# Buffer used for the token activations in the nested overflow path of the expert layer

A Trainium2 kernel in Tile, reviewed for correctness before it was run.

## The reference

~~~python
import jax, jax.numpy as jnp
from jax import lax
import numpy as np
import math
D_MODEL = 1024
BATCH = 1
SEQ = 256
DEPTH = 1
A_HEADS = 8
A_KV_HEADS = 2
A_HEAD_DIM = 64
IDX_HEADS = 8
IDX_DIM = 64
TOPK_MAX = 256
B_HEADS = 8
B_HEAD_DIM = 64
A_WIDTH = A_HEADS * A_HEAD_DIM
B_WIDTH = B_HEADS * B_HEAD_DIM
MIX_WIDTH = A_WIDTH + B_WIDTH
A_KV_WIDTH = A_KV_HEADS * A_HEAD_DIM
IDX_Q_WIDTH = IDX_HEADS * IDX_DIM
IN_SPLITS = (A_WIDTH, A_KV_WIDTH, A_KV_WIDTH, IDX_Q_WIDTH, IDX_DIM, IDX_HEADS,
             B_WIDTH, B_WIDTH, B_WIDTH, B_HEADS)
IN_COLS = sum(IN_SPLITS)
Q_BLOCK = 128
N_GROUPS = 4
EXPERTS_PER_GROUP = 8
N_EXPERTS = N_GROUPS * EXPERTS_PER_GROUP
TOPK_EXPERT = 2
D_FF_EXPERT = D_MODEL // 4
N_MOD = 6
EPS = 1e-6
def rms_norm(x, g):
    xf = x.astype(jnp.float32)
    y = xf * lax.rsqrt(jnp.mean(xf * xf, axis=-1, keepdims=True) + EPS)
    return (y * g.astype(jnp.float32)).astype(x.dtype)
def alibi_slopes(n):
    return jnp.exp2(-8.0 * jnp.arange(1, n + 1, dtype=jnp.float32) / n)
def to_blocks(a, nb):
    return jnp.moveaxis(a.reshape(a.shape[0], nb, Q_BLOCK, *a.shape[2:]), 1, 0)
def dsa_attention(q, k, v, iq, ik, iw):
    bsz, L = q.shape[0], q.shape[1]
    n_top = min(TOPK_MAX, L // 4)
    nb = L // Q_BLOCK
    rep = A_HEADS // A_KV_HEADS
    slopes = alibi_slopes(A_HEADS).reshape(A_KV_HEADS, rep)
    scale = A_HEAD_DIM ** -0.5
    kpos = jnp.arange(L)
    ikf = ik.astype(jnp.float32)
    def block(args):
        qb, iqb, iwb, t0 = args
        tpos = t0 + jnp.arange(Q_BLOCK)
        dots = jnp.einsum('bqhd,bsd->bqhs', iqb.astype(jnp.float32), ikf)
        score = jnp.einsum('bqh,bqhs->bqs', iwb.astype(jnp.float32), jax.nn.relu(dots))
        causal = kpos[None, :] <= tpos[:, None]
        score = jnp.where(causal[None], score, -jnp.inf)
        _, idx = lax.top_k(score, n_top)
        valid = idx <= tpos[None, :, None]
        ksel = jax.vmap(lambda kb, ib: kb[ib])(k, idx)
        vsel = jax.vmap(lambda vb, ib: vb[ib])(v, idx)
        qg = qb.reshape(bsz, Q_BLOCK, A_KV_HEADS, rep, A_HEAD_DIM)
        logits = jnp.einsum('bqgrd,bqkgd->bqgrk', qg, ksel).astype(jnp.float32) * scale
        dist = (tpos[None, :, None] - idx).astype(jnp.float32)
        logits = logits - slopes[None, None, :, :, None] * dist[:, :, None, None, :]
        logits = jnp.where(valid[:, :, None, None, :], logits, -jnp.inf)
        p = jax.nn.softmax(logits, axis=-1).astype(v.dtype)
        o = jnp.einsum('bqgrk,bqkgd->bqgrd', p, vsel)
        return o.reshape(bsz, Q_BLOCK, A_WIDTH)
    out = lax.map(block, (to_blocks(q, nb), to_blocks(iq, nb), to_blocks(iw, nb),
                          jnp.arange(nb, dtype=jnp.int32) * Q_BLOCK))
    return jnp.moveaxis(out, 0, 1).reshape(bsz, L, A_WIDTH)
def forgetting_attention(q, k, v, log_f):
    bsz, L = q.shape[0], q.shape[1]
    nb = L // Q_BLOCK
    scale = B_HEAD_DIM ** -0.5
    cum = jnp.cumsum(log_f, axis=1)
    cum_k = jnp.transpose(cum, (0, 2, 1))
    kpos = jnp.arange(L)
    def block(args):
        qb, cb, t0 = args
        tpos = t0 + jnp.arange(Q_BLOCK)
        logits = jnp.einsum('bqhd,bshd->bhqs', qb, k).astype(jnp.float32) * scale
        logits = logits + jnp.transpose(cb, (0, 2, 1))[..., None] - cum_k[:, :, None, :]
        causal = kpos[None, :] <= tpos[:, None]
        logits = jnp.where(causal[None, None], logits, -jnp.inf)
        p = jax.nn.softmax(logits, axis=-1).astype(v.dtype)
        o = jnp.einsum('bhqs,bshd->bqhd', p, v)
        return o.reshape(bsz, Q_BLOCK, B_WIDTH)
    out = lax.map(block, (to_blocks(q, nb), to_blocks(cum, nb),
                          jnp.arange(nb, dtype=jnp.int32) * Q_BLOCK))
    return jnp.moveaxis(out, 0, 1).reshape(bsz, L, B_WIDTH)
def hybrid_mixer(h, w_in, b_forget, g_out_a, g_out_b, w_out):
    bsz, L, _ = h.shape
    proj = h @ w_in
    (aq, ak, av, iq, ik, iw, bq, bk, bv, bf) = jnp.split(
        proj, list(np.cumsum(IN_SPLITS)[:-1]), axis=-1)
    oa = dsa_attention(aq.reshape(bsz, L, A_HEADS, A_HEAD_DIM),
                       ak.reshape(bsz, L, A_KV_HEADS, A_HEAD_DIM),
                       av.reshape(bsz, L, A_KV_HEADS, A_HEAD_DIM),
                       iq.reshape(bsz, L, IDX_HEADS, IDX_DIM), ik, iw)
    log_f = jax.nn.log_sigmoid(bf.astype(jnp.float32) + b_forget.astype(jnp.float32))
    ob = forgetting_attention(bq.reshape(bsz, L, B_HEADS, B_HEAD_DIM),
                              bk.reshape(bsz, L, B_HEADS, B_HEAD_DIM),
                              bv.reshape(bsz, L, B_HEADS, B_HEAD_DIM), log_f)
    o = jnp.concatenate([rms_norm(oa, g_out_a), rms_norm(ob, g_out_b)], axis=-1)
    return o @ w_out
def hierarchical_moe(h, w_group, b_group, w_router, b_router, w_gate, w_up, w_down):
    bsz, L, d = h.shape
    t = h.reshape(-1, d)
    g_logits = (t @ w_group).astype(jnp.float32) + b_group.astype(jnp.float32)
    g_prob = jax.nn.softmax(g_logits, axis=-1)
    g_sel = jnp.argmax(g_logits, axis=-1)
    p_group = jnp.take_along_axis(g_prob, g_sel[:, None], axis=1)[:, 0]
    e_all = jnp.einsum('nd,gde->nge', t, w_router).astype(jnp.float32) + b_router.astype(jnp.float32)
    e_logits = jnp.take_along_axis(e_all, g_sel[:, None, None], axis=1)[:, 0]
    top_v, top_i = lax.top_k(e_logits, TOPK_EXPERT)
    w_top = jax.nn.softmax(top_v, axis=-1) * p_group[:, None]
    eid = g_sel[:, None] * EXPERTS_PER_GROUP + top_i
    comb = jnp.sum(jax.nn.one_hot(eid, N_EXPERTS, dtype=jnp.float32) * w_top[..., None], axis=1)
    hg = jnp.einsum('nd,edf->nef', t, w_gate)
    hu = jnp.einsum('nd,edf->nef', t, w_up)
    a = jax.nn.silu(hg) * hu * comb[:, :, None].astype(h.dtype)
    y = jnp.einsum('nef,efd->nd', a, w_down)
    return y.reshape(bsz, L, d)
def first_inputs(seed: int = 0) -> dict:
    key = jax.random.key(seed)
    ks = jax.random.split(key, 20)
    f32 = jnp.float32
    nrm = lambda k, shape, s: jax.random.normal(k, shape, f32) * s
    return {
        'x': nrm(ks[0], (BATCH, SEQ, D_MODEL), 1.0),
        'c': nrm(ks[1], (BATCH, D_MODEL), 1.0),
        'w_ada': nrm(ks[2], (DEPTH, D_MODEL, N_MOD * D_MODEL), 0.5 * D_MODEL ** -0.5),
        'b_ada': nrm(ks[3], (DEPTH, N_MOD * D_MODEL), 0.01),
        'g_mix': 1.0 + nrm(ks[4], (DEPTH, D_MODEL), 0.01),
        'w_in': nrm(ks[5], (DEPTH, D_MODEL, IN_COLS), D_MODEL ** -0.5),
        'b_forget': jax.random.uniform(ks[6], (DEPTH, B_HEADS), f32, 1.0, 4.0),
        'g_out_a': 1.0 + nrm(ks[7], (DEPTH, A_WIDTH), 0.01),
        'g_out_b': 1.0 + nrm(ks[8], (DEPTH, B_WIDTH), 0.01),
        'w_out': nrm(ks[9], (DEPTH, MIX_WIDTH, D_MODEL), MIX_WIDTH ** -0.5),
        'g_ffn': 1.0 + nrm(ks[10], (DEPTH, D_MODEL), 0.01),
        'w_group': nrm(ks[11], (DEPTH, D_MODEL, N_GROUPS), D_MODEL ** -0.5),
        'b_group': nrm(ks[12], (DEPTH, N_GROUPS), 0.01),
        'w_router': nrm(ks[13], (DEPTH, N_GROUPS, D_MODEL, EXPERTS_PER_GROUP), D_MODEL ** -0.5),
        'b_router': nrm(ks[14], (DEPTH, N_GROUPS, EXPERTS_PER_GROUP), 0.01),
        'w_gate': nrm(ks[15], (DEPTH, N_EXPERTS, D_MODEL, D_FF_EXPERT), D_MODEL ** -0.5),
        'w_up': nrm(ks[16], (DEPTH, N_EXPERTS, D_MODEL, D_FF_EXPERT), D_MODEL ** -0.5),
        'w_down': nrm(ks[17], (DEPTH, N_EXPERTS, D_FF_EXPERT, D_MODEL), D_FF_EXPERT ** -0.5),
        'g_final': 1.0 + nrm(ks[18], (D_MODEL,), 0.01),
    }
def first_block(x, c, w_ada, b_ada, g_mix, w_in, b_forget, g_out_a, g_out_b, w_out,
              g_ffn, w_group, b_group, w_router, b_router, w_gate, w_up, w_down, g_final):
    for l in range(DEPTH):
        mod = (jax.nn.silu(c) @ w_ada[l] + b_ada[l])[:, None, :]
        shift_m, scale_m, gate_m, shift_f, scale_f, gate_f = jnp.split(mod, N_MOD, axis=-1)
        h = rms_norm(x, g_mix[l]) * (1.0 + scale_m) + shift_m
        x = x + gate_m * hybrid_mixer(h, w_in[l], b_forget[l], g_out_a[l], g_out_b[l], w_out[l])
        h = rms_norm(x, g_ffn[l]) * (1.0 + scale_f) + shift_f
        x = x + gate_f * hierarchical_moe(h, w_group[l], b_group[l], w_router[l], b_router[l],
                                          w_gate[l], w_up[l], w_down[l])
    return rms_norm(x, g_final)
HG_HEADS = 4
HG_KDIM = 128
HG_VDIM = 128
HG_WIDTH = HG_HEADS * HG_KDIM
CHUNK = 32
LRU_WIDTH = 512
LRU_BLOCKS = 8
LRU_BLOCK_DIM = LRU_WIDTH // LRU_BLOCKS
CONV_WIDTH = 4
LRU_C = 8.0
D_MIX = HG_WIDTH + LRU_WIDTH
D_IN = 4 * HG_WIDTH + 2 * LRU_WIDTH
D_FF = -(-8 * D_MODEL // (3 * 256)) * 256
def rms_norm_2(x, w):
    xf = x.astype(jnp.float32)
    y = xf * lax.rsqrt(jnp.mean(xf * xf, axis=-1, keepdims=True) + EPS)
    return (y * w.astype(jnp.float32)).astype(x.dtype)
def hgrn2_mix(q, f_logit, i, g, lb, norm_w):
    B, S, _ = q.shape
    out_dtype = q.dtype
    qf = jax.nn.silu(q.astype(jnp.float32))
    f = lb + (1.0 - lb) * jax.nn.sigmoid(f_logit.astype(jnp.float32))
    log_f = jnp.log(f)
    k = 1.0 - f
    v = i.astype(jnp.float32)
    n_chunks = S // CHUNK
    def to_chunks(t, d):
        return t.reshape(B, n_chunks, CHUNK, HG_HEADS, d).transpose(1, 0, 3, 2, 4)
    qc, kc, gc, vc = to_chunks(qf, HG_KDIM), to_chunks(k, HG_KDIM), to_chunks(log_f, HG_KDIM), to_chunks(v, HG_VDIM)
    causal = jnp.tril(jnp.ones((CHUNK, CHUNK), dtype=bool))
    def step(state, xs):
        q_, k_, lg, v_ = xs
        b = jnp.cumsum(lg, axis=-2)
        b_last = b[..., -1:, :]
        q_dec = q_ * jnp.exp(b)
        k_dec = k_ * jnp.exp(-b)
        scores = jnp.where(causal, jnp.einsum('bhtk,bhsk->bhts', q_dec, k_dec), 0.0)
        o = jnp.einsum('bhts,bhsv->bhtv', scores, v_) + jnp.einsum('bhtk,bhkv->bhtv', q_dec, state)
        k_state = k_ * jnp.exp(b_last - b)
        new_state = jnp.exp(b_last)[..., 0, :, None] * state + jnp.einsum('bhsk,bhsv->bhkv', k_state, v_)
        return new_state, o
    state0 = jnp.zeros((B, HG_HEADS, HG_KDIM, HG_VDIM), jnp.float32)
    _, o = lax.scan(step, state0, (qc, kc, gc, vc))
    o = o.transpose(1, 0, 3, 2, 4).reshape(B, S, HG_HEADS, HG_VDIM)
    o = o * lax.rsqrt(jnp.mean(o * o, axis=-1, keepdims=True) + EPS) * norm_w.astype(jnp.float32)
    o = o * jax.nn.silu(g.astype(jnp.float32).reshape(B, S, HG_HEADS, HG_VDIM))
    return o.reshape(B, S, HG_WIDTH).astype(out_dtype)
def rglru_mix(xb, gate_b, conv_w, conv_b, wa, ba, wx, bx, a_param):
    B, S, W = xb.shape
    out_dtype = xb.dtype
    x_pad = jnp.pad(xb, ((0, 0), (CONV_WIDTH - 1, 0), (0, 0)))
    xc = conv_b + sum(x_pad[:, tap:tap + S] * conv_w[tap] for tap in range(CONV_WIDTH))
    xc = xc.astype(jnp.float32)
    xblk = xc.reshape(B, S, LRU_BLOCKS, LRU_BLOCK_DIM)
    r = jax.nn.sigmoid(jnp.einsum('bsnd,nde->bsne', xblk, wa.astype(jnp.float32)).reshape(B, S, W) + ba)
    ig = jax.nn.sigmoid(jnp.einsum('bsnd,nde->bsne', xblk, wx.astype(jnp.float32)).reshape(B, S, W) + bx)
    log_a = -LRU_C * r * jax.nn.softplus(-a_param.astype(jnp.float32))
    a = jnp.exp(log_a)
    b_in = jnp.sqrt(-jnp.expm1(2.0 * log_a)) * (ig * xc)
    def combine(lhs, rhs):
        a1, b1 = lhs
        a2, b2 = rhs
        return a1 * a2, a2 * b1 + b2
    _, h = lax.associative_scan(combine, (a, b_in), axis=1)
    y = h * jax.nn.gelu(gate_b.astype(jnp.float32), approximate=True)
    return y.astype(out_dtype)
def second_inputs(seed: int = 0) -> dict:
    key = jax.random.key(seed)
    ks = jax.random.split(key, 20)
    f32 = jnp.float32
    nrm = lambda k, shape, scale: (jax.random.normal(k, shape, f32) * scale)
    s_lru = jax.random.uniform(ks[12], (DEPTH, LRU_WIDTH), f32, 0.9, 0.999) ** (1.0 / LRU_C)
    return {
        'x': nrm(ks[0], (BATCH, SEQ, D_MODEL), 1.0),
        'mix_norm_w': 1.0 + nrm(ks[1], (DEPTH, D_MODEL), 0.02),
        'w_in': nrm(ks[2], (DEPTH, D_MODEL, D_IN), D_MODEL ** -0.5),
        'hg_lb': nrm(ks[3], (DEPTH + 1, HG_WIDTH), 0.5),
        'hg_norm_w': 1.0 + nrm(ks[4], (DEPTH, HG_VDIM), 0.02),
        'conv_w': nrm(ks[5], (DEPTH, CONV_WIDTH, LRU_WIDTH), CONV_WIDTH ** -0.5),
        'conv_b': nrm(ks[6], (DEPTH, LRU_WIDTH), 0.02),
        'lru_wa': nrm(ks[7], (DEPTH, LRU_BLOCKS, LRU_BLOCK_DIM, LRU_BLOCK_DIM), LRU_BLOCK_DIM ** -0.5),
        'lru_ba': nrm(ks[8], (DEPTH, LRU_WIDTH), 0.02),
        'lru_wx': nrm(ks[9], (DEPTH, LRU_BLOCKS, LRU_BLOCK_DIM, LRU_BLOCK_DIM), LRU_BLOCK_DIM ** -0.5),
        'lru_bx': nrm(ks[10], (DEPTH, LRU_WIDTH), 0.02),
        'lru_a': jnp.log(s_lru) - jnp.log1p(-s_lru),
        'w_out': nrm(ks[11], (DEPTH, D_MIX, D_MODEL), D_MIX ** -0.5),
        'ffn_norm_w': 1.0 + nrm(ks[13], (DEPTH, D_MODEL), 0.02),
        'w_gate_up': nrm(ks[14], (DEPTH, D_MODEL, 2 * D_FF), D_MODEL ** -0.5),
        'w_down': nrm(ks[15], (DEPTH, D_FF, D_MODEL), D_FF ** -0.5),
        'final_norm_w': 1.0 + nrm(ks[16], (D_MODEL,), 0.02),
    }
def second_block(x, mix_norm_w, w_in, hg_lb, hg_norm_w, conv_w, conv_b, lru_wa, lru_ba,
              lru_wx, lru_bx, lru_a, w_out, ffn_norm_w, w_gate_up, w_down, final_norm_w):
    lb_all = jnp.cumsum(jax.nn.softmax(hg_lb.astype(jnp.float32), axis=0), axis=0)
    h = x
    for l in range(DEPTH):
        xn = rms_norm_2(h, mix_norm_w[l])
        proj = jnp.einsum('bsd,de->bse', xn, w_in[l])
        q, f_logit, i_v, g, lru_x, lru_gate = jnp.split(
            proj, [HG_WIDTH, 2 * HG_WIDTH, 3 * HG_WIDTH, 4 * HG_WIDTH, 4 * HG_WIDTH + LRU_WIDTH], axis=-1)
        o_hg = hgrn2_mix(q, f_logit, i_v, g, lb_all[l], hg_norm_w[l])
        o_lru = rglru_mix(lru_x, lru_gate, conv_w[l], conv_b[l], lru_wa[l], lru_ba[l],
                          lru_wx[l], lru_bx[l], lru_a[l])
        mixed = jnp.concatenate([o_hg, o_lru], axis=-1)
        h = h + jnp.einsum('bse,ed->bsd', mixed, w_out[l])
        hn = rms_norm_2(h, ffn_norm_w[l])
        gate, up = jnp.split(jnp.einsum('bsd,df->bsf', hn, w_gate_up[l]), 2, axis=-1)
        h = h + jnp.einsum('bsf,fd->bsd', jax.nn.silu(gate) * up, w_down[l])
    return rms_norm_2(h, final_norm_w)
def setup_inputs(seed=0):
    out = dict(first_inputs(seed))
    for name, value in second_inputs(seed + 1).items():
        if name != "x":
            out[name + "_2"] = value
    return out
def reference(
    x, c, w_ada, b_ada, g_mix, w_in, b_forget, g_out_a, g_out_b, w_out, g_ffn, w_group, b_group,
    w_router, b_router, w_gate, w_up, w_down, g_final, mix_norm_w_2, w_in_2, hg_lb_2,
    hg_norm_w_2, conv_w_2, conv_b_2, lru_wa_2, lru_ba_2, lru_wx_2, lru_bx_2, lru_a_2, w_out_2,
    ffn_norm_w_2, w_gate_up_2, w_down_2, final_norm_w_2,
):
    x = first_block(
        x, c, w_ada, b_ada, g_mix, w_in, b_forget, g_out_a, g_out_b, w_out, g_ffn, w_group,
        b_group, w_router, b_router, w_gate, w_up, w_down, g_final,
    )
    return second_block(
        x, mix_norm_w_2, w_in_2, hg_lb_2, hg_norm_w_2, conv_w_2, conv_b_2, lru_wa_2, lru_ba_2,
        lru_wx_2, lru_bx_2, lru_a_2, w_out_2, ffn_norm_w_2, w_gate_up_2, w_down_2,
        final_norm_w_2,
    )
_drawn_inputs = setup_inputs
def setup_inputs(seed=0):
    import zlib
    import numpy as np
    out = dict(_drawn_inputs(seed))
    spreads = {}
    factors = {'g_mix': 2.753,
     'g_out_a': 8.0,
     'g_out_b': 8.0,
     'g_ffn': 7.174,
     'b_group': 8.0,
     'b_router': 8.0,
     'g_final': 15.637,
     'mix_norm_w_2': 3.579,
     'hg_norm_w_2': 24.143,
     'lru_ba_2': 55.975,
     'lru_bx_2': 40.81,
     'ffn_norm_w_2': 13.013,
     'final_norm_w_2': 7.468,
     'conv_b_2': 5.985}
    for name, (base, spread) in spreads.items():
        noise = np.random.default_rng([zlib.crc32(name.encode()), seed]).standard_normal(out[name].shape)
        drawn = base * np.exp(spread * noise) if base else spread * noise
        out[name] = __import__('jax').numpy.asarray(drawn.astype(out[name].dtype))
    for name, factor in factors.items():
        out[name] = (out[name] * factor).astype(out[name].dtype)
    return out
~~~

## The kernel before

This version deadlocked:

~~~text
DeadlockException: Deadlock detected!
Tile xg_2700 (needed by I-2696, BassTileConditionalBlock from kernel.py::1121) is waiting for a slot of tag 'xg' (without tag= or offset=, a tile's tag is its name) of pool 'm1' (bufs=2); only 1 of that tag's slots is held (by xg_2566), but this control-flow block can't start until as many are free as its body uses.
Tile ed_6901 (needed by I-6902, InstDMACopy from kernel.py::209) is waiting for a slot of tag 'raw3' of pool 'raw3' (bufs=5); all of that tag's slots are held by eg_2138, eg_2552, eg_2554, eg_2556, eu_2558.
If the tiles on a line above must be live at the same time, raise bufs= for their tag or give some of them another tag.
  line 1687, in kernel: with tile.TileContext(nc) as tc:
~~~

Parts that the change does not touch are left out, as marked.

~~~python
from contextlib import ExitStack
import concourse.bass as bass
import concourse.tile as tile
from concourse import mybir
from concourse._compat import with_exitstack
FT = mybir.dt.float32
FR = mybir.dt.float32r
BF = mybir.dt.bfloat16
I32 = mybir.dt.int32
AF = mybir.ActivationFunctionType
OP = mybir.AluOpType
AX = mybir.AxisListType
PSUM = bass.MemoryType.PSUM
T = 256
D = 1024
EPS = 1e-6
NEG = -(2.0 ** 100)
GONE = -3.0e38
SLOTS = 32
NEXP = 32
YF = 2
XGB = 2
RAW1 = 11
HALVES = ((0, 512), (512, 512))
LAST = ((0,512),(512,384),(896,128))
RING = [1, 1, 2, 2, 1, 1, 1, 1, 1, 2, 1, 1, 2, 2, 1, 1, 3, 3, 3, 3]
AGAIN = RING[:4] + [3] + RING[4:]
@with_exitstack
def tile_block(ctx: ExitStack, tc: tile.TileContext, A, out):
# ... lines 30 to 34 left out
    const = ctx.enter_context(tc.tile_pool(name="const", bufs=1))
    raw = ctx.enter_context(tc.tile_pool(name="raw", bufs=RAW1))
    ps = ctx.enter_context(tc.tile_pool(name="ps", bufs=8, space=PSUM))
    small = ctx.enter_context(tc.tile_pool(name="small", bufs=2))
    def bank(shape, name):
        return ps.tile(shape, FT, name=name, tag="bank")
    RAW = 2048
    trickle = []
    def load(name, shape, *src):
# ... lines 44 to 46 left out
        t = raw.tile([128, RAW], FT, name=name, tag="raw")
# ... lines 48 to 71 left out
    def split(src, name, n, eng=dve):
        hi = spl.tile([128, 1024], FR, name=name + "h", tag="hi")[:, :n]
        lo = spl.tile([128, 1024], FR, name=name + "l", tag="lo")[:, :n]
# ... lines 75 to 91 left out
    c8 = const.tile([128, 8], FT, name="c8")
    act.dma_start(c8, dram("c", 0, [[8, 128], [1, 8]]))
    bcol = const.tile([128, 6, 8], FT, name="bcol")
    act.dma_start(bcol, dram("b_ada", 0, [[8, 128], [D, 6], [1, 8]]))
    gcol = const.tile([128, 2, 8], FT, name="gcol")
# ... lines 97 to 103 left out
    WIN = 2896
    def win_load(c0, n):
        return [load_cols(f"win{c0}_{k}", "w_in", WIN, c0, n, 4 * k, 4) for k in range(2)]
    xt = const.tile([128, 2, D], FT, name="xt")
    modrow = const.tile([128, 2, D], FT, name="modrow")
# ... lines 109 to 111 left out
    raw2 = pr2.enter_context(tc.tile_pool(name="raw2", bufs=RING.count(2)))
    p1 = ExitStack()
    a1 = p1.enter_context(tc.tile_pool(name="a1", bufs=1, side="right"))
    spl = p1.enter_context(tc.tile_pool(name="spl1", bufs=3, side="right"))
    a0 = p1.enter_context(tc.tile_pool(name="a0", bufs=1, side="right"))
    iqT = a1.tile([128, 4, T], FT, name="iqT", tag="iq")
    bqT = a1.tile([128, 4, T], FT, name="bqT", tag="bq")
    hTh = raw2.tile([128, 8, T], FR, name="hTh", tag="raw2")
    hTl = raw2.tile([128, 8, T], FR, name="hTl", tag="raw2")
    bkv = raw2.tile([128, 2, 4, T], FT, name="bkv", tag="raw2")
    bkT, bv = bkv[:, 0], bkv[:, 1].rearrange("p a b -> p (a b)").rearrange("p (t n) -> p t n", t=2)
    aqk = raw2.tile([128, 8, T], FT, name="aqk", tag="raw2")
    aqT, akv, ikw, ikT = aqk[:, 0:4], aqk[:, 4:6], aqk[0:80, 6], aqk[:, 7]
    prob1 = raw2.tile([128, 8, T], FT, name="prob1", tag="raw2")
# ... lines 126 to 132 left out
    w_bf = const.tile([128, 8, 8], FT, name="w_bf")
    small_load(w_bf, dram("w_in", 2888, [[8 * WIN, 128], [WIN, 8], [1, 8]]))
    small_load(gcol[:, 1], dram("g_ffn", 0, [[8, 128], [1, 8]]))
    rows = a1.tile([64, 128], FT, name="rows")
    pool.memset(rows, 0.0)
    ROW = {}
# ... lines 139 to 147 left out
    cols = const.tile([128, 64], FT, name="cols")
    bfr = a1.tile([1, 8], FT, name="bfr")
    small_load(bfr, dram("b_forget", 0, [[8, 1], [1, 8]]))
    wst = a1.tile([128, 5, 64], FT, name="wst")
    small_load(wst[:, 0, 0:32], dram("w_group", 0, [[32, 128], [1, 32]]))
    small_load(wst[:, 1:5], dram("w_router", 0, [[64, 128], [8 * D, 4], [1, 64]]))
    rb = const.tile([36, 1], FT, name="rb")
# ... lines 155 to 164 left out
    COLS = {"bq": (1352, 512), "bk": (1864, 512), "bv": (2376, 512), "aq": (0, 512)}
# ... lines 166 to 183 left out
    ORDER = [[4 * q + c for c in range(4)] for q in range(NEXP // 4)]
    loads = [(e, k) for u in ORDER for k in "gud" for e in u]
    W, last = {}, []
    def load_experts(n):
        for _ in range(n):
# ... lines 189 to 196 left out
            t = pool_.tile([128, RAW], FT, name=f"e{k}", tag=tag)
# ... lines 198 to 210 left out
    def woa_load():
        for i in range(2):
            w = raw.tile([128, RAW], FT, name=f"woa{i}", tag="raw")
# ... lines 214 to 219 left out
    ident = const.tile([128, 128], FT, name="ident")
# ... lines 221 to 223 left out
    ident_b = const.tile([128, 128], BF, name="ident_b")
    dve.tensor_copy(ident_b, ident)
    ones = const.tile([128, 128], FT, name="ones")
    dve.memset(ones, 1.0)
    epsc = const.tile([128, 2], FT, name="epsc")
    dve.memset(epsc[:, 0:1], EPS)
    dve.memset(epsc[:, 1:2], EPS * EPS)
    selh = a1.tile([128, 2, 128], FT, name="selh")
# ... lines 232 to 234 left out
    dup = a1.tile([80, 128], FT, name="dup")
    for o in range(2):
        dve.tensor_copy(dup[:, 64 * o:64 * o + 64], ident[:80, 0:64])
    maskb = a1.tile([128, 128], BF, name="maskb")
# ... lines 239 to 241 left out
    negsel = a1.tile([128, 8, 128], BF, name="negsel")
# ... lines 243 to 246 left out
    dist = a1.tile([128, T], FT, name="dist", tag="fin", bufs=3)
    pool.iota(dist, pattern=[[1, T]], base=-128, channel_multiplier=-1,
              allow_small_or_imprecise_dtypes=True)
    ali = a1.tile([128, 8, T], BF, name="ali")
# ... lines 251 to 254 left out
    trib = const.tile([128, 128], BF, name="trib")
# ... lines 256 to 258 left out
    oneb = const.tile([128, 128], BF, name="oneb")
    pool.memset(oneb, 1.0)
    top2 = const.tile([128, 2, 8], FT, name="top2")
    pool.memset(top2, 3.0e38)
    rev = const.tile([128, 4], FT, name="rev")
    pool.iota(rev, pattern=[[-1, 4]], base=9, channel_multiplier=0,
              allow_small_or_imprecise_dtypes=True)
    sg = small.tile([128, 8], FT, name="sg")
    act.activation(sg, c8, AF.Sigmoid)
    cs = const.tile([128, 8], FT, name="cs")
    dve.tensor_mul(cs, sg, c8)
    csr = a1.tile([128, 8, 32], FT, name="csr")
    dve.tensor_copy(csr, cs[:, :, None].to_broadcast([128, 8, 32]))
    modcol = const.tile([128, 4, 8], FT, name="modcol")
    def ada(v):
# ... lines 274 to 282 left out
        part = a1.tile([128, 512], FT, name="part", tag="fin", bufs=3)
# ... lines 284 to 319 left out
    def rstd_of(ssq, n, name, post=None):
        t = small.tile(list(ssq.shape), FT, name=name + "s", tag="ns")
        held(act.activation(t, ssq, AF.Sqrt, bias=epsc[:, 0:1], scale=1.0 / n))
        r = post if post is not None else small.tile(list(ssq.shape), FT, name=name + "r", tag="nr")
        dve.reciprocal(r, t)
        return r
    def sumsq(src, name, junk):
        s = small.tile([128, 1], FT, name=name)
# ... lines 328 to 342 left out
    def scaled(banks, scale, bias, hi, lo, keep):
        for j in range(8):
# ... lines 345 to 349 left out
            else:
                act.activation(hi[:, j], p, AF.Identity, bias=bias[:, j:j + 1], scale=sc)
                full = keep.tile([128, T], FT, name="full", tag="fin", bufs=3)
# ... lines 353 to 368 left out
    ac = small.tile([128, 8], FT, name="ac")
    dve.scalar_tensor_tensor(ac, modcol[:, 1], 1.0, gcol[:, 0], op0=OP.add, op1=OP.mult)
    rsa = const.tile([128, 2], FT, name="rsa")
    rsb = a1.tile([128, 2], FT, name="rsb")
    ssq = a1.tile([128, 4], FT, name="ssq")
    af = const.tile([128, 8], FT, name="af")
    wr = const.tile([128, 8, 36], FT, name="wr")
# ... lines 376 to 379 left out
    av = a0.tile([128, 2, 128], FT, name="av")
    iw = a1.tile([128, 2, 16], FT, name="iw")
    cumR = a1.tile([128, T], BF, name="cumR")
    pool.memset(cumR, 0.0)
    cumq = a1.tile([128, 2, 2, 4], FT, name="cumq")
    obT = a1.tile([128, 4, T], FR, name="obT")
    obL = a1.tile([128, 4, T], FR, name="obL")
    oa = []
    def proj_fm(w, dst, scale, perm=False):
        banks = []
        for jp in range(4):
            def cut(jp=jp):
# ... lines 392 to 394 left out
                hi = spl.tile([128, 1024], FR, name="wih", tag="hi")
                lo = spl.tile([128, 1024], FR, name="wil", tag="lo")
# ... lines 397 to 414 left out
    def proj_ik():
        def cut():
            hi = spl.tile([128, 1024], FR, name="ikh", tag="hi")[:, :640].rearrange("p (j n) -> p j n", j=8)
            lo = spl.tile([128, 1024], FR, name="ikl", tag="lo")[:, :640].rearrange("p (j n) -> p j n", j=8)
# ... lines 419 to 476 left out
    def proj_out(part_, oh, ol, rs):
        acc, kept = [], []
        for r in range(4):
            def cut(r=r):
                return split(wo[2 * part_ + r // 2][:, r % 2], "wo", 1024)
            def prod(hi, lo, r=r):
# ... lines 483 to 485 left out
                def add(t, half):
# ... lines 487 to 490 left out
                    else:
                        g_ = a1.tile([128, 512], FT, name="gated", tag="fin", bufs=3)
# ... lines 493 to 517 left out
    def forget():
# ... lines 519 to 527 left out
        z = a1.tile([128, 2, 8], FT, name="z")
        dve.tensor_tensor(z, iw[:, :, 8:16], p[:, None, :].to_broadcast([128, 2, 8]), op=OP.add)
        na = a1.tile([128, 2, 8], FT, name="na")
# ... lines 531 to 533 left out
        lf = a1.tile([128, 2, 8], FT, name="lf")
# ... lines 535 to 539 left out
        cum = a1.tile([8, T], FT, name="cum", tag="fin", bufs=3)
        dve.tensor_tensor_scan(cum, ones[0:8, 0:1].to_broadcast([8, T]), p, 0.0, op0=OP.mult, op1=OP.add)
        rest = a1.tile([8, T], FT, name="rest", tag="fin", bufs=3)
# ... lines 543 to 553 left out
    def indexer(t):
# ... lines 555 to 557 left out
        sc = a1.tile([128, n], FT, name=f"sc{t}")
# ... lines 559 to 561 left out
        rl = prob1 if t else a0.tile([128, 8, n], FT, name="rl", tag="P0")
# ... lines 563 to 582 left out
        m8 = a1.tile([128, 8], FT, name="m8", bufs=2)
# ... lines 584 to 588 left out
        sb = a1.tile([128, n], BF, name=f"selb{t}")
# ... lines 590 to 592 left out
    def attn(kind, t):
# ... lines 594 to 620 left out
        P = prob1 if t else a0.tile([128, 8, n], FT, name=kind + "P", tag="P0")
        mx = a1.tile([128, 8], FT, name=kind + "mx", tag="mx", bufs=2)
        bias = a1.tile([128, 8], FT, name=kind + "bi", tag="bi", bufs=2)
        sm = a1.tile([128, 8], FT, name=kind + "sm", tag="sm", bufs=2)
        rc = a1.tile([128, 8], FT, name=kind + "rc", tag="rc", bufs=2)
# ... lines 626 to 644 left out
        PT = a1.tile([128, t + 1, 8, 128], FT, name=kind + "PT", tag="PT", bufs=1)
# ... lines 646 to 668 left out
        sq = a1.tile([128, 4, 128], FT, name="sq", tag="fin", bufs=3)
        act.activation(sq, po, AF.Square)
        ov = a1.tile([128, 4, 128], FT, name="ov", tag="fin", bufs=3)
# ... lines 672 to 729 left out
    def rstd_b():
        oa.extend([a1.tile([128, 4, T], FR, name="oaT", tag="iq"), a1.tile([128, 4, T], FR, name="oaL", tag="bq")])
# ... lines 732 to 736 left out
    def router_weights():
# ... lines 738 to 743 left out
        rbr = const.tile([128, 36], FT, name="rbr")
        rbb = a1.tile([36, 128], FT, name="rbb", tag="fin", bufs=3)
# ... lines 746 to 776 left out
    m1 = p2.enter_context(tc.tile_pool(name="m1", bufs=1, side="right", reuse_waits="tile"))
    raw3 = p2.enter_context(tc.tile_pool(name="raw3", bufs=AGAIN.count(3), side="right", reuse_waits="tile"))
    xn2 = raw3.tile([128, RAW], FT, name="xn2", tag="raw3").rearrange("p (t d) -> p t d", t=2)
    tc.keep_in_program_order(pool.memset(xn2[:, 0, 0:1], 0.0))
    load_experts(RING.count(3))
    lg = m1.tile([128, 2, 36], FT, name="lg")
    le32 = m1.tile([128, 2, NEXP], FT, name="le32", tag="le32")
    iota1 = m1.tile([128, 2 * SLOTS], FT, name="iota1")
    pool.iota(iota1, pattern=[[1, 2 * SLOTS]], base=1, channel_multiplier=0,
              allow_small_or_imprecise_dtypes=True)
    gone = m1.tile([128, 2, NEXP], FT, name="gone", tag="gone")
    selb = m1.tile([128, 2, NEXP], BF, name="selb")
    pos1 = m1.tile([128, 2, NEXP], FT, name="pos1")
    rs2 = m1.tile([128, 2], FT, name="rs2")
    ss2 = m1.tile([128, 2, 2], FT, name="ss2")
    q2 = m1.tile([128, 2], FT, name="q2")
    gmx = m1.tile([128, 2], FT, name="gmx")
    gsel = m1.tile([128, 2, 2, 4], FT, name="gsel")
    gfi = m1.tile([128, 2], FT, name="gfi")
    top = m1.tile([128, 2, 8], FT, name="top")
    xn3 = m1.tile([128, 3, 2, 8, 128], BF, name="xn3")
    xh = [m1.tile([128, 8, 128], FT, name="h2", tag="xg", bufs=XGB).rearrange("p (a j) n -> p a j n", a=2),
          [m1.tile([128, 4, 128], FT, name="h2", tag="yf", bufs=YF) for _ in range(2)]]
    xh[0] = [xh[0][:, 0], xh[0][:, 1]]
    P0 = m1.tile([128, 2, 4, SLOTS], FT, name="P0", tag="sl")
    pos_ = bank([128, 2, NEXP], "p_pos")
    halves = [slice(0, 512), slice(512, 1024)]
    lgb = [None, None]
# ... lines 805 to 845 left out
        mm(pos_[:, t], trib, selb[:, t], t == 0, True)
    def places(t):
        held(dve.scalar_tensor_tensor(pos1[:, t], pos_[:, t], 1.0, selb[:, t], op0=OP.add, op1=OP.mult))
        held(dve.tensor_tensor(P0[:, t], iota1[:, None, 0:SLOTS].to_broadcast([128, 4, SLOTS]),
                               pos1[:, t, 0:4, None].to_broadcast([128, 4, SLOTS]), op=OP.is_equal))
    PP, XG = {}, {}
    P0f = P0.rearrange("p t e s -> p t (e s)")
    xgb = [bank([128, 4, 128], "p_xg") for _ in range(2)]
    def gather_t(t, js):
        for j in js:
            mm(xgb[j // 4][:, j % 4], xnj[:, t, j], P0f[:, t], t == 0 and j % 4 == 0, t == 1)
    def gather_mm(u, banks, t):
        for j in range(8):
            for i in range(3):
                mm(banks[j // 4][:, j % 4], xn3[:, i, t, j], PP[u][:, t],
                   t == 0 and j % 4 == 0 and i == 0, t == 1 and i == 2)
    def cut3(src, parts, step):
        if step == 0:
            held(act.activation(parts[0], src, AF.Copy))
            held(dve.tensor_tensor(src, src, parts[0], op=OP.subtract))
        else:
            held(act.activation(parts[1], src, AF.Copy))
            held(dve.tensor_tensor(parts[2], src, parts[1], op=OP.subtract))
    holding += [True, True]
    square(0, 0)
    square(0, 1)
    rstd(0, 0)
    rstd(0, 1)
    add_out(1, 0)
    turned(0, 0)
    turned(0, 1)
    normed(0)
    add_out(1, 1)
    logits(0)
    trb.append(turn_x(1))
    square(1, 0)
    square(1, 1)
    rstd(1, 0)
    groups(0)
    turned(1, 0)
    turned(1, 1)
    rstd(1, 1)
    normed(1)
    warm(1)
    experts(0)
    logits(1)
    rank(0)
    warm(2)
    places(0)
    gather_t(0, range(6))
    groups(1)
    experts(1)
    rank(1)
    gather_t(0, range(6, 8))
    places(1)
    gather_t(1, range(8))
    def onehot(u, pos, slot):
        n = pos.shape[2]
        P = m1.tile([128, 2, 4, SLOTS], BF, name="Pq", tag="Pq", bufs=3)[:, :, 0:n]
        for t in range(2):
            dve.tensor_tensor(P[:, t], slot[:, None, :].to_broadcast([128, n, SLOTS]),
                              pos[:, t, :, None].to_broadcast([128, n, SLOTS]), op=OP.is_equal)
        PP[u] = P.rearrange("p t e s -> p t (e s)")
    def gather(u, banks=None):
        n = 4 * SLOTS
        xg = m1.tile([128, 8, 128], FT, name="xg", tag="xg", bufs=XGB)[:, :, 0:n]
        if not banks:
            banks = [bank([128, 4, 128], "p_xg")[:, :, 0:n] for _ in range(2)]
            for t in range(2):
                gather_mm(u, banks, t)
        for jq in range(2):
            b = banks[jq]
            for jj in range(4):
                j = 4 * jq + jj
                if jj % 2:
                    held(act.activation(xg[:, j], b[:, jj], AF.Identity, bias=bf_[:, j:j + 1],
                                        scale=af[:, j:j + 1]))
                else:
                    held(dve.tensor_scalar(xg[:, j], b[:, jj], af[:, j:j + 1], bf_[:, j:j + 1],
                                           op0=OP.mult, op1=OP.add))
        XG[u] = xg
    gather(0, xgb)
    for step in range(2):
        for t in range(2):
            cut3(xnj[:, t], [xn3[:, i, t] for i in range(3)], step)
    del holding[:]
    onehot(0, pos1[:, :, 0:4], iota1[:, 0:SLOTS])
    p = bank([128, NEXP], "p_cnt")
    mm(p, oneb, selb[:, 0], True, False)
    mm(p, oneb, selb[:, 1], False, True)
    counts = m1.tile([128, 2, NEXP], FT, name="counts", tag="gone")[:, 0]
    dve.tensor_copy(counts, p)
    nv = m1.tile([128, 2, 2], FT, name="nv")
    dve.tensor_scalar(nv[:, 0], gmx, -1.0, None, op0=OP.mult)
    dve.tensor_scalar(nv[:, 1], top[:, :, 0], -1.0, None, op0=OP.mult)
    pg = m1.tile([128, 2], FT, name="pg")
    w1 = m1.tile([128, 2], FT, name="w1")
    comb = le32
    for t in range(2):
        act.activation(gsel[:, t, 0], lg[:, t, 0:4], AF.Exp, bias=nv[:, 0, t:t + 1], accum_out=pg[:, t:t + 1])
        act.activation(w1[:, t:t + 1], top[:, t, 1:2], AF.Exp, bias=nv[:, 1, t:t + 1])
        act.activation(comb[:, t], le32[:, t], AF.Exp, bias=nv[:, 1, t:t + 1])
    dve.tensor_scalar(w1, w1, 1.0, None, op0=OP.add)
    dve.tensor_tensor(w1, w1, pg, op=OP.mult)
    dve.reciprocal(w1, w1)
    for t in range(2):
        dve.scalar_tensor_tensor(comb[:, t], comb[:, t], w1[:, t:t + 1], selb[:, t], op0=OP.mult, op1=OP.mult)
    comb3 = m1.tile([128, 2, NEXP, 3], BF, name="comb3")
    crest = m1.tile([128, 2, NEXP], FT, name="crest")
    dve.tensor_copy(comb3[:, :, :, 0], comb)
    dve.tensor_tensor(crest, comb, comb3[:, :, :, 0], op=OP.subtract)
    dve.tensor_copy(comb3[:, :, :, 1], crest)
    dve.tensor_tensor(comb3[:, :, :, 2], crest, comb3[:, :, :, 1], op=OP.subtract)
    nu = len(ORDER)
    REST = 2
    top1 = m1.tile([128, nu + 2], FT, name="top1")
    dve.tensor_reduce(top1[:, 0:nu], counts.rearrange("p (u e) -> p u e", u=nu), axis=AX.X, op=OP.max)
    dve.tensor_tensor(top1[:, nu:nu + 1], top1[:, 0:1], top1[:, nu - 1:nu], op=OP.max)
    dve.tensor_scalar(top1[:, nu:nu + 1], top1[:, nu:nu + 1], float(SLOTS), None, op0=OP.add)
    dve.tensor_reduce(top1[:, nu + 1:nu + 2], top1[:, 1:nu + 1], axis=AX.X, op=OP.max)
    dve.scalar_tensor_tensor(top1[:, REST:REST + 1], top1[:, nu + 1:nu + 2], -float(SLOTS), top1[:, REST:REST + 1],
                             op0=OP.add, op1=OP.max)
    cnti = m1.tile([128, nu + 2], I32, name="cnti")
    dve.tensor_copy(cnti, top1)
    class Unit:
        pass
    def gate_up(st, k):
        if k == "g":
            st.b = bank([128, 512], "p_gu")
        o = 0 if k == "g" else 256
        for j in range(8):
            for c, e in enumerate(st.es):
                s0 = SLOTS * c
                mm(st.b[SLOTS * c:SLOTS * c + SLOTS, o:o + 256], XG[st.u][:, j, s0:s0 + SLOTS], W[e, k][:, j],
                   j == 0 and o == 0, j == 7)
    def slots(st):
        P = PP[st.u]
        b = bank([128, 2, 128], "p_pw")
        for t in range(2):
            mm(b[:st.n, t], P[:, t], ident_b, t == 0, t == 1)
        st.PT = m1.tile([128, 2, 128], FT, name="PTs", tag="PTs", bufs=2)
        act.activation(st.PT[:st.n], b[:st.n], AF.Copy)
        b = bank([128, 3], "p_cs")
        for t in range(2):
            for c, e in enumerate(st.es):
                s0 = SLOTS * c
                mm(b[SLOTS * c:SLOTS * c + SLOTS], P[:, t, s0:s0 + SLOTS], comb3[:, t, e], t == 0, t == 1)
        st.cs = m1.tile([128, 1], FT, name="cslot", bufs=2)
        dve.tensor_reduce(st.cs[:st.n], b[:st.n], axis=AX.X, op=OP.add)
    def silu(st):
        st.s = m1.tile([128, 256], FT, name="sl", tag="sl")
        act.activation(st.s[:st.n], st.b[:st.n, 0:256], AF.Silu)
        dve.tensor_tensor(st.s[:st.n], st.s[:st.n], st.b[:st.n, 256:512], op=OP.mult)
    def turn(st):
        b = bank([128, 2, 128], "p_at")
        for f in range(2):
            st.turned = pe.transpose(b[:, f, :st.n], st.s[:st.n, f::2], ident[:st.n, :st.n]).ins
        st.aT = m1.tile([128, 2, 128], FT, name="aT", tag="aT", bufs=2)
        act.activation(st.aT[:, :, :st.n], b[:, :, :st.n], AF.Copy)
    def down(st, pieces=HALVES):
        for o, w in pieces:
            hs = slice(o, o + w)
            b = bank([128, 512], "p_dn")[:, :w]
            for f in range(2):
                for c, e in enumerate(st.es):
                    cs_ = slice(SLOTS * c, SLOTS * c + SLOTS)
                    mm(b[cs_], st.aT[:, f, cs_], W[e, "d"][:, f, hs], f == 0, f == 1)
            yf = m1.tile([128, 512], FT, name="yf", tag="yf", bufs=YF)[:st.n, :w]
            held(dve.scalar_tensor_tensor(yf, b[:st.n], st.cs[:st.n], modrow[:st.n, 1, hs], op0=OP.mult, op1=OP.mult))
            st.y[o] = yf
    def scatter(st, pieces=HALVES):
        for o, w in pieces:
            for t in range(2):
                hs = slice(o, o + w)
                b = bank([128, 512], "p_sc")[:, :w]
                mm(b, st.PT[:st.n, t], st.y[o], True, True)
                held(dve.tensor_add(xt[:, t, hs], xt[:, t, hs], b))
    def fallback():
        rv = nc.values_load(cnti[0:1, nu + 1:nu + 2])
        with tc.If(rv > 2 * SLOTS):
            over = m1.tile([128, 2, NEXP], FT, name="over", tag="gone")
            for cap, es in ((1, slice(0, 4)), (2, slice(4, NEXP - 4)), (1, slice(NEXP - 4, NEXP))):
                dve.scalar_tensor_tensor(over[:, :, es], pos1[:, :, es], float(cap * SLOTS), comb[:, :, es],
                                         op0=OP.is_gt, op1=OP.mult)
            def quarter(name, e, i, n):
                w = m1.tile([128, 512], FT, name="f_w", tag="yf", bufs=YF).rearrange("p (a b) -> p a b", b=n)
                pool.dma_start(w, dram(name, e * D * 256 + i * 512, [[2048, 128], [n, 512 // n], [1, n]]))
                return w
            for t in range(2):
                banks = [bank([128, 4, 128], "p_tr") for _ in range(2)]
                for j in range(8):
                    for i in range(3):
                        mm(banks[j // 4][:, j % 4], xn3[:, i, t, j], ident_b, j % 4 == 0 and i == 0, i == 2)
                h2f = m1.tile([128, 8, 128], FT, name="f_h", tag="xg", bufs=XGB)
                for j in range(8):
                    dve.tensor_scalar(h2f[:, j], banks[j // 4][:, j % 4], af[:, j:j + 1], bf_[:, j:j + 1],
                                      op0=OP.mult, op1=OP.add)
                for e in range(NEXP):
                    b = bank([128, 512], "f_gu")
                    for name, o in (("w_gate", 0), ("w_up", 256)):
                        for i in range(4):
                            w = quarter(name, e, i, 256)
                            for jj in range(2):
                                j = 2 * i + jj
                                mm(b[:, o:o + 256], h2f[:, j], w[:, jj], j == 0 and o == 0, j == 7)
                    s_ = m1.tile([128, 512], FT, name="f_s", tag="yf", bufs=YF)[:, :256]
                    act.activation(s_, b[:, 0:256], AF.Silu)
                    dve.scalar_tensor_tensor(s_, s_, over[:, t, e:e + 1], b[:, 256:512], op0=OP.mult, op1=OP.mult)
                    p = bank([128, 2, 128], "f_t")
                    for f in range(2):
                        pe.transpose(p[:, f], s_[:, f::2], ident)
                    aT = m1.tile([128, 2, 128], FT, name="f_a", tag="aT", bufs=2)
                    act.activation(aT, p, AF.Copy)
                    p = [bank([128, 512], "f_d") for _ in range(2)]
                    for f in range(2):
                        for half in range(2):
                            w = quarter("w_down", e, 2 * f + half, 512)
                            mm(p[half], aT[:, f], w[:, 0], f == 0, f == 1)
                    for half in range(2):
                        hs = slice(half * 512, half * 512 + 512)
                        y_ = m1.tile([128, 512], FT, name="f_y", tag="yf", bufs=YF)
                        dve.tensor_mul(y_, p[half], modrow[:, 1, hs])
                        dve.tensor_add(xt[:, t, hs], xt[:, t, hs], y_)
    def norm_row(i, n):
        for half in range(2):
            s = slice(half * 512, half * 512 + 512)
            tc.keep_in_program_order(
                pool.dma_start(modrow[0:1, i, s], dram(n, 512 * half, [[D, 1], [1, 512]])))
            yield
            p = bank([128, 512], "p_row")
            mm(p, ones[0:1, :], modrow[0:1, i, s], True, True)
            act.activation(modrow[:, i, s], p, AF.Copy)
            yield
    def constants2():
        lb0, lb1 = col("hg_lb_2", 0, 4), col("hg_lb_2", 4, 4)
        lm = small.tile([128, 4], FT, name="lm")
        dve.tensor_tensor(lm, lb0, lb1, op=OP.max)
        le = small.tile([128, 2, 4], FT, name="le")
        dve.tensor_tensor(le[:, 0], lb0, lm, op=OP.subtract)
        dve.tensor_tensor(le[:, 1], lb1, lm, op=OP.subtract)
        act.activation(le, le, AF.Exp)
        dve.tensor_tensor(lm, le[:, 0], le[:, 1], op=OP.add)
        dve.reciprocal(lm, lm)
        lb = const.tile([128, 4], FT, name="lb")
        dve.tensor_tensor(lb, le[:, 0], lm, op=OP.mult)
        oml = const.tile([128, 4], FT, name="oml")
        dve.tensor_scalar(oml, lb, -1.0, 1.0, op0=OP.mult, op1=OP.add)
        la_ = col("lru_a_2", 0, 4)
        ax = small.tile([128, 4], FT, name="ax")
        dve.scalar_tensor_tensor(ax, la_, -1.0, la_, op0=OP.mult, op1=OP.min)
        act.activation(ax, ax, AF.Exp)
        zz = small.tile([128, 4], FT, name="zz")
        dve.tensor_scalar(zz, ax, 2.0, None, op0=OP.add)
        dve.reciprocal(zz, zz)
        dve.tensor_tensor(zz, zz, ax, op=OP.mult)
        z2 = small.tile([128, 4], FT, name="z2")
        dve.tensor_tensor(z2, zz, zz, op=OP.mult)
        ser = small.tile([128, 4], FT, name="ser")
        dve.tensor_scalar(ser, z2, 1.0 / 17, 1.0 / 15, op0=OP.mult, op1=OP.add)
        for k in (13, 11, 9, 7, 5, 3, 1):
            dve.tensor_tensor(ser, ser, z2, op=OP.mult)
            dve.tensor_scalar(ser, ser, 1.0 / k, None, op0=OP.add)
        dve.scalar_tensor_tensor(ser, ser, 2.0, zz, op0=OP.mult, op1=OP.mult)
        neg_a = small.tile([128, 4], FT, name="neg_a")
        dve.tensor_scalar(neg_a, la_, -1.0, 0.0, op0=OP.mult, op1=OP.max)
        dve.tensor_tensor(ser, ser, neg_a, op=OP.add)
        sp8 = const.tile([128, 4], FT, name="sp8")
        dve.tensor_scalar(sp8, ser, 8.0, None, op0=OP.mult)
        return lb, oml, sp8
    def prepare(u):
        es = ORDER[u]
        onehot(u, pos1[:, :, es[0]:es[0] + 4], iota1[:, 0:SLOTS])
        gather(u)
    def branch(st):
        rv = nc.values_load(cnti[0:1, st.u:st.u + 1])
        with tc.If(rv > SLOTS, label=f"more{st.u}"):
            x = Unit()
            x.u, x.es, x.n, x.y = NEXP + st.u, st.es, st.n, {}
            onehot(x.u, pos1[:, :, st.es[0]:st.es[0] + 4], iota1[:, SLOTS:])
            gather(x.u)
            gate_up(x, "g")
            gate_up(x, "u")
            silu(x)
            slots(x)
            turn(x)
            down(x)
            scatter(x)
            if st.u == REST:
                fallback()
    units = []
    for u, es in enumerate(ORDER):
        st = Unit()
        st.u, st.es, st.n, st.y = u, es, SLOTS * len(es), {}
        units.append(st)
    for k, st in enumerate(units):
        n = len(st.es)
        if 0 < k < nu - 1:
            branch(st)
        if k == 0:
            holding += [True, True]
        gate_up(st, "g")
        load_experts(n)
        gate_up(st, "u")
        load_experts(n + (k == 0))
        if k == 0:
            gate_row_end()
            del holding[:]
        silu(st)
        if k < nu - 1:
            prepare(k + 1)
        slots(st)
        turn(st)
        if k < nu - 2:
            with tc.issue_after(st.turned):
                tc.mark_branch_hint_location(f"more{k + 1}", "LikelyTaken", [mybir.EngineType.PE])
        if st is not units[-1]:
            down(st)
            load_experts(n)
            scatter(st)
        if k == 0:
            gr = modrow[0:24, 0, 0:128]
            for i, n in enumerate(("g_final", "mix_norm_w_2", "ffn_norm_w_2")):
                pool.dma_start(gr[8 * i:8 * i + 8], dram(n, 0, [[128, 8], [1, 128]]))
        if k == 2:
            lb, oml, sp8 = constants2()
            p = bank([128, 24], "p_gg")
            pe.transpose(p, gr, ident[:24, :24])
            gcols = const.tile([128, 24], FT, name="gcols")
            dve.tensor_copy(gcols, p)
            gg = const.tile([128, 8], FT, name="gg")
            dve.tensor_mul(gg, gcols[:, 0:8], gcols[:, 8:16])
            nr = norm_row(0, "g_final")
        if 2 <= k <= 5:
            next(nr)
    pr2.close()
    spl = ctx.enter_context(tc.tile_pool(name="spl3", bufs=3, reuse_waits="tile"))
    xp = ctx.enter_context(tc.tile_pool(name="xp", bufs=2, reuse_waits="tile"))
    s2s = small.tile([128, 2], FT, name="s2s")
    s1s = small.tile([128, 2], FT, name="s1s")
    q = const.tile([128, 2], FT, name="q")
    r12 = const.tile([128, 2], FT, name="r12")
    Xh = xp.tile([128, 8, T], FR, name="Xh", tag="X")
    Xl = xp.tile([128, 8, T], FR, name="Xl", tag="X")
    tc.keep_in_program_order(act.activation(small.tile([128, 1], FT, name="nt"), epsc[:, 0:1], AF.Sqrt))
    def features(src, js, g):
        for j0 in js[::2]:
            n = min(2, js[-1] + 1 - j0)
            p = bank([128, 2, T], "p_tr")
            for t in range(2):
                for j in range(j0, j0 + n):
                    held_pe(pe.transpose(p[:, j - j0, t * 128:t * 128 + 128], src[:, t, 128 * j:128 * j + 128], ident))
            for j in range(j0, j0 + n):
                held(act.activation(Xh[:, j], p[:, j - j0], AF.Copy, scale=g[:, j:j + 1]))
                held(dve.scalar_tensor_tensor(Xl[:, j], p[:, j - j0], g[:, j:j + 1], f32(Xh[:, j]),
                                              op0=OP.mult, op1=OP.subtract))
    def w2_load(c0):
        w = []
        for k in range(2):
            n = 2 if c0 == 512 and k == 0 else 1
            src = [dram("w_in_2", (4 * k + 4 * i // n) * 128 * 3072 + c0,
                        [[3072, 128], [128 * 3072, 4 // n], [1, 512]]) for i in range(n)]
            w.append(load(f"w2_{c0}_{k}", (4, 512), *src))
        return w
    w_f, w_q, w_x, w_v, w_lg, w_g = [w2_load(c0) for c0 in (512, 0, 2048, 1024, 2560, 1536)]
    def w2_split(w, jp, eng=dve):
        return split(w[jp // 2][:, 2 * (jp % 2):2 * (jp % 2) + 2, :].rearrange("p a b -> p (a b)"),
                     "w2", 1024, eng)
    def fm2(w, done, on_pool=()):
        banks = []
        for jp in range(4):
            def prod(hi, lo, jp=jp):
                if jp == 0:
                    banks.extend(bank([128, 2, T], "p_w2") for _ in range(2))
                for jj in range(2):
                    for m in range(4):
                        j = 2 * jp + jj
                        s = slice(jj * 512 + m * 128, jj * 512 + m * 128 + 128)
                        mm3(banks[m // 2][:, m % 2], (hi[:, s], lo[:, s]), (Xh[:, j], Xl[:, j]),
                            j == 0 and m % 2 == 0, j == 7)
                if jp == 3:
                    done(banks)
            yield lambda jp=jp: w2_split(w, jp, pool if jp in on_pool else dve), prod
    st = fm2(w_f, lambda b: fbanks.extend(b), (0,1,))
    fbanks = []
    steps, cuts = [], []
    holding.append(True)
    holding.append(True)
# ... lines 1233 to 1244 left out
    b1 = p3.enter_context(tc.tile_pool(name="b1", bufs=1, reuse_waits="tile"))
    wo2 = {i: load(f"wo2_{i}", (2, D), dram("w_out_2", 256 * i * D, [[D, 128], [128 * D, 2], [1, D]]))
           for i in (2, 3, 0, 1)}
    DFF = 2816
# ... lines 1249 to 1269 left out
    def hb(name):
        return b1.tile([128, 4, T + 3], FT, name=name, tag="hb", bufs=8)
    def h4(name):
        return hb(name).rearrange("p h t -> p (h t)")[:, :1024].rearrange("p (h t) -> p h t", h=4)
    v_ = b1.tile([128, 2, 512], FT, name="v_")
    SS = b1.tile([128, 7, 512], FT, name="SS")
    def junk(i):
        return SS[:, 2 * i:2 * i + 2].rearrange("p a b -> p (a b)")
    HG = {}
# ... lines 1279 to 1326 left out
    scT = b1.tile([128, 2, 4, 128], FT, name="scT")
    kst = b1.tile([128, 2, 4, 128], FT, name="kst")
    def chunks():
        SS_ = SS.rearrange("p c (h v) -> p c h v", h=4)
# ... lines 1331 to 1403 left out
    def hr(name):
        return b1.tile([128, 4, T], FR, name=name, tag="hb", bufs=8)
    MH = {}
# ... lines 1407 to 1422 left out
    def hg_out():
        qd, sg2 = HG["qd"], HG["sg"]
        for t in range(2):
# ... lines 1426 to 1435 left out
            o_ = b1.tile([128, 4, 128], FT, name="o_", tag="tm", bufs=3)
            act.activation(o_, b, AF.Square)
            s4 = small.tile([128, 4], FT, name="s4")
            dve.tensor_reduce(s4, o_, axis=AX.X, op=OP.add)
            r4 = rstd_of(s4, 128, "r4")
            og = b1.tile([128, 4, 128], FT, name="og", tag="tm", bufs=3)
# ... lines 1442 to 1446 left out
        for t in range(2):
# ... lines 1448 to 1451 left out
            ot = b1.tile([128, 4, 128], FT, name="ot", tag="tm", bufs=3)
# ... lines 1453 to 1486 left out
    FF = {}
    def gate_up2(fg):
        banks = []
        n_ = 0
        for jq in range(2):
            for k in range(2):
                def prod(hi, lo, jq=jq, k=k, n_=n_):
# ... lines 1494 to 1501 left out
                    if n_ == 3:
                        for fi in range(2):
                            sl = b1.tile([128, T], FT, name="sl2", tag="sl2", bufs=2)
# ... lines 1505 to 1507 left out
                            a_ = b1.tile([128, 2, T], FR, name="a_", tag="tm", bufs=3)
# ... lines 1509 to 1528 left out
    def over_tokens(r, rB=None):
        d = b1.tile([128, 2, 128], FT, name="diag", tag="tm", bufs=3)
# ... lines 1531 to 1534 left out
        if rB is None:
            rB = b1.tile([128, T], FT, name="rB", tag="sl2", bufs=2)
        held(act.activation(rB, p, AF.Copy))
        return rB
    r1 = const.tile([128, 2], FT, name="r1")
    rB2 = b1.tile([128, T], FT, name="rB2", tag="rB")
# ... lines 1541 to 1569 left out
    def blocks():
        for n in ("lru_wa_2", "lru_wx_2"):
            b = b1.tile([128, 4, 128], FT, name=n)
# ... lines 1573 to 1578 left out
    maskm = b1.tile([128, 128], FT, name="maskm")
# ... lines 1580 to 1591 left out
    Xh = xp.tile([128, 8, T], FR, name="Xh", tag="X")
    Xl = xp.tile([128, 8, T], FR, name="Xl", tag="X")
    rB5 = b1.tile([128, T], FT, name="rB5", tag="rB")
    r5 = const.tile([128, 2], FT, name="r5")
    q = const.tile([128, 2], FT, name="q5")
    def stats5():
        jk = b1.tile([128, 7, 512], FT, name="jk", tag="SS").rearrange("p a b -> p (a b)")
# ... lines 1599 to 1626 left out
    sst = b1.tile([128, 7, 512], FT, name="og2", tag="SS")
    jk, og_ = sst[:, 0], sst[:, 1:5].rearrange("p (t h) n -> p t h n", t=2)
    ss = small.tile([128, 2, 2], FT, name="ss5")
    q = small.tile([128, 2], FT, name="ss5q")
    tc.keep_in_program_order(act.activation(small.tile([128, 1], FT, name="nt"), epsc[:, 0:1], AF.Sqrt))
# ... lines 1632 to 1668 left out
_INS = ['x', 'c', 'w_ada', 'b_ada', 'g_mix', 'w_in', 'b_forget', 'g_out_a', 'g_out_b', 'w_out', 'g_ffn',
# ... lines 1670 to 1673 left out
def kernel(**inputs):
# ... lines 1675 to 1680 left out
    for name in _INS:
        a = np.ascontiguousarray(inputs[name])
        arrays[f"in_{name}_dram"] = a
        A[name] = nc.dram_tensor(f"in_{name}_dram", a.shape, mybir.dt.from_np(a.dtype),
                                 kind="ExternalInput").ap()
    out = nc.dram_tensor("out_0_dram", (1, T, D), FT, kind="ExternalOutput").ap()
# ... lines 1687 to 1691 left out
~~~

## The change

The overflow path inside the conditional block for unit `REST` runs all 32 experts, with weights in `over` that are nonzero only for tokens beyond the slots, and it needs a [128, 8, 128] fp32 buffer for the modulated tokens of each half. The build had stopped because that block asked for two slots of tag `xg` while the current unit already held one of the two. The change drops the separate `f_h` tile. The path now writes into the `xg` tile that the enclosing block's second-round unit has already gathered and consumed, so the block needs only one slot.

~~~diff
--- before.py
+++ after.py
@@ -1035,9 +1035,9 @@
                 banks = [bank([128, 4, 128], "p_tr") for _ in range(2)]
                 for j in range(8):
                     for i in range(3):
                         mm(banks[j // 4][:, j % 4], xn3[:, i, t, j], ident_b, j % 4 == 0 and i == 0, i == 2)
-                h2f = m1.tile([128, 8, 128], FT, name="f_h", tag="xg", bufs=XGB)
+                h2f = XG[NEXP + REST]
                 for j in range(8):
                     dve.tensor_scalar(h2f[:, j], banks[j // 4][:, j % 4], af[:, j:j + 1], bf_[:, j:j + 1],
                                       op0=OP.mult, op1=OP.add)
                 for e in range(NEXP):
~~~

## The check

The check is the build for the chip, then a run in the instruction-level simulator with its race detector on. The run must end, and the outputs must be finite and agree with the reference within bounds. The ways it can end:

A. it passes
B. a data race: two accesses to the same memory (SBUF, PSUM or DRAM) that nothing orders, a PSUM bank conflict among them
C. a semaphore race: a wait that different increments can meet, or an increment or clear that is not ordered with a wait and can change what the wait sees
D. deadlock or hang: instructions wait on each other for ever, whether the build finds the cycle, the simulator stops, or the run times out
E. NaN or inf turns up in an output or on the way
F. wrong values: finite, but they differ from the reference by more than the check allows
G. a read of memory that was never written or still holds another tile's data, or an access out of bounds
H. the build refuses the kernel: no space, an operand or instruction that the hardware rules do not allow, or a check of the builder such as low-precision accumulation
I. the chip stops the program with an error

## The review, before the run

**Slots of `xg` (bufs=2).** The stuck block is the k=2 call of `branch`, the only one that contains `fallback()`. At that point `XG[2]`, written by `prepare(2)` during k=1, is held because `gate_up(units[2])` comes after the branch. The old body wrote one `xg` in `gather(x.u)` and two `f_h`, so it asked for both slots. The new body writes one `xg` tile. `XG[1]` is released by `gate_up(units[1])`, so 2 − 1 = 1 slot is free and 1 is needed. The blocks for k=1 and k=3..6 also need one.

**Second line of the message, `raw3`.** The AGAIN ring has 21 places, and load 45 (`ed_6901`) takes the place of load 24 (`eg_2138`, first gate weight of unit 2). Load 24 is freed by `gate_up(units[2], "g")`, directly after the block. Loads 45–48, 49–52 and 53–56 replace 24–27, 28–31 and 32–35, each group just after its last reader. This wait follows from the block and is no second cycle.

**Other tags the k=2 block needs.**
- `yf` (2): the tiles of `down(units[1])` are released by `scatter(units[1])`, before the branch.
- `aT` (2): released by `down(units[1])`.
- `Pq` (3): only `PP[2]` is held, and one is needed.
- `gone` (1): `counts` was last read by the `top1` reduction.
- `sl`, `PTs`, `cslot`: free.
- Banks (8): everything issued before the branch has been evacuated, and the k=1 block already got through with a similar demand.

**Nested block.** When the inner `If` starts, `x` is finished with its `yf`, `aT` and banks. `XG[34]` stays held, but the inner body asks for no `xg`. Inside it, `f_w`, `f_s` and `f_y` rotate through two `yf` slots. Each tile's last read comes before the tile two places later needs that slot, so no cycle forms.

**Index and shape.** `x.u = NEXP + st.u` is 34 when `st.u == REST`, and `h2f = XG[NEXP + REST]` reads key 34. `gather(x.u)` sets that key before `fallback()` is traced. The slice `[:, :, 0:n]` has n = 4·32 = 128, so the view is the full [128, 8, 128] FT tile. `h2f[:, j]` has the same shape and dtype as before.

**Overwriting.** The last readers of the gathered values are the matmuls of `gate_up(x, "g")` and `gate_up(x, "u")`. `slots`, `turn`, `down` and `scatter` use `PT`, `cs`, `s`, `aT` and `y`. The DVE writes of `h2f` for t=0 follow those PE reads, and the writes for t=1 follow the t=0 expert matmuls. Both are write-after-read on one tracked tile. No later code reads `XG[34]`; `gate_up(units[2])` reads `XG[2]`.

**Uninitialised reads.** For each t, all eight `h2f[:, j]` are written before the expert loop reads them. If only `top1` forces the branch, `x` gathers zeros plus the bias, which is finite.

**Numerics.** The formula `banks * af + bf_` is unchanged. The caps 1, 2, 1 still match the units with and without a second round.

**PSUM and space.** Bank use is unchanged. No tag grows, since `f_h` had the same size as `xg`.

**Least trust.** Two places deserve it. One is a tile first written in the outer conditional and last used in the inner one, whose release must wait for the inner block. The nesting machinery already carries `xn3`, `pos1`, `comb` and `xt` inward, so this looks covered. The other is the stretch that the stopped scheduler never reached. The last unit is cut into three `LAST` pieces against `YF = 2`, and its `down` comes after `pr2.close()` in lines not shown. The third `yf` needs only the PE scatter of the first piece, which does not wait on DVE, so a cycle is unlikely.

Chances: A 74, B 3, C 1, D 11, E 1, F 4, G 3, H 2, I 1.

Forecast: A.

## The result

The version passed the check. It also gave the right result on a Trainium2 chip.

## Why

**Which block was stuck, and who held what.** The earlier message says that a conditional block needed more `xg` slots than the one left free, with `bufs=2` and one slot held by `xg_2566`. Only one call of `branch` had a body that allocated more than one tile of that tag: the k=2 call, where `if st.u == REST:` traces `fallback()`. The tool numbers agree. From `eu_2558` (its DMA 2559), `silu` takes 2560 to 2562 and `onehot` 2563 to 2565, so 2566 is the `xg` of the `prepare` just after. The jump from `xg_2700` to `ed_6901` fits the 32-expert body of `fallback`.

In code order, `prepare(2)` in the k=1 trip writes the held tile first. The block comes next. The held tile's readers, `gate_up(st, "g")` and `gate_up(st, "u")` of unit 2, come last. So the block waited for a tile whose last readers stand behind it.

**Why one slot is now enough.** The body used to allocate `xg` in `gather(x.u)` and `f_h` once per `t`. With `h2f = XG[NEXP + REST]` it allocates one tile of the tag. One slot is held and one is free. The earlier stop and this pass, with that single line changed, decide this point.

**The `raw3` line was a follower.** Lines that apply the ring are left out, but if it goes by load index, load 24 (unit 2, gate) takes the slot that load 45 (unit 3, down) needs. That matches the names `eg_2138` and `ed_6901`. Load 45 is issued in the k=2 trip, after the block and after `gate_up(st, "g")`, which last reads load 24. Once the block can start, this wait ends. The pass shows no second cycle.

**Right tile.** `x.u` is `NEXP + st.u`, which is 34 at `REST = 2`, and `XG[u] = xg` stores it before `fallback()` is traced. The slice `[:, :, 0:n]` has n = 4 · 32 = 128, so shape and dtype equal those of the old tile. Writing `XG[REST]` instead would have overwritten unit 2's gathered tokens before `gate_up` read them, giving wrong values whenever the overflow path is taken (not run).

**Overwriting consumed data.** The only readers of the gathered values are the matmuls in `gate_up(x, "g")` and `gate_up(x, "u")`, both traced before `fallback()`. Later steps of `x` use `PT`, `cs`, `s`, `aT` and `y`. The VectorE writes for t=0 must follow those reads, and the writes for t=1 must follow the t=0 expert matmuls. It is one tile, so both are tracked write-after-read pairs. Calling `fallback()` before the two `gate_up(x, ...)` calls would have destroyed unit 34's input (not run).

**No read before the write.** For each `t`, the loop over `j` writes all eight `h2f[:, j]` before the expert loop reads any.

**What is not settled.** The inner body runs only under `rv > 2 * SLOTS`, on counts taken from the inputs. Nothing shown tells whether any block was entered, in the simulator or on the chip. The build checked the slots of these bodies. Their arithmetic, and the run-time order of writes to the shared tile, may not have been exercised.

## On a chip

A simulator pass leaves open effects of silicon timing. The chip run here gave the right result, so no such effect showed in that run on the paths that these inputs took. Whether the overflow bodies were among those paths rests on nothing shown.

## The review in hindsight

The review chose A and was right. The deciding step was the count "2 − 1 = 1 slot is free and 1 is needed", together with placing the block between `prepare(2)` and `gate_up(units[2])`. It also read the message's second line correctly, as a wait that "follows from the block and is no second cycle".

It then closed the danger that sharing brings, by listing the last readers of the gathered tile and checking that key 34 is not key 2.

Gaps remain. It reasoned about the overflow path's values and order, but never asked whether the inputs reach `rv > 2 * SLOTS`. A pass says less about that arithmetic than about the slots. It also fixed the block as k=2 from the code alone, where the tile numbers in the message would have confirmed it. And its remark that the PE scatter of the first piece "does not wait on DVE" is not exact: in `scatter` as printed the matmul reads `st.y[o]`, which VectorE writes in `down`. That write comes earlier, so the remark's conclusion does not fall with it.

## What to carry to other kernels

A conditional block that cannot start until its body's slots are free must be counted as a whole: for each tag, take the tiles that its body uses, nested blocks included, but at most `bufs` of them (`yf` here rotates many tiles through two slots), add the tiles held across it that its body does not use, and compare the sum with `bufs`. When such a deadlock is cured by reusing a tile already in the block, list every reader of the old contents and check that all come before the first new write, and that the key names the inner tile and not the outer one. When a message lists several waits, place each in code order, because a later one may only follow from the first.
